# A change to a kernel

A Trainium2 kernel in raw Bass. Each change is traced through the code before it is run; then its result is given, and at the end why.

## The inputs

From the reference program:

~~~python
D_MODEL = 1024
BATCH = 1
SEQ = 256
DEPTH = 4
DEC_BATCH = 8
DEC_SEQ = 8
PAST_LEN = 1024
PAGE_SIZE = 128
N_HEADS = 16
HEAD_DIM = D_MODEL // N_HEADS
D_FF = 2816
RMS_EPS = 1e-6
ROPE_THETA = 10000.0
N_MIXERS = 4
LAYER_PATTERN = ('chunk_mlp', 'swa', 'short_conv', 'nsa')
CM_WIDTH = D_MODEL
CM_CHUNK = 128
CM_GROUPS = 4
SWA_KV_HEADS = 2
SWA_WINDOW = 128
SC_WIDTH = D_MODEL
SC_CONV_W = 3
NSA_KV_HEADS = 2
NSA_CMP_LEN = 32
NSA_CMP_STRIDE = 16
NSA_CMP_HIDDEN = 256
NSA_SEL_LEN = 64
NSA_SEL_TOP = 16
NSA_WINDOW = 128
NSA_Q_BLOCK_PROMPT = 64
NSA_Q_BLOCK_SAMPLE = 1
NEG_INF = -1e30
FORCE_SCORE = 1e9
kernel_name = 'hybrid_chunkmlp_swa_shortconv_nsa_decode_step'
_drawn_inputs = setup_inputs
def setup_inputs(seed: int = 0) -> dict:
    key = jax.random.key(seed)
    ks = iter(jax.random.split(key, 32))
    def nrm(shape, scale):
        return jax.random.normal(next(ks), shape, jnp.float32) * scale
    n_pages = PAST_LEN // PAGE_SIZE
    n_used = DEC_BATCH * n_pages
    n_pool = n_used + n_used // 4
    qd = N_HEADS * HEAD_DIM
    page_table = jax.random.permutation(next(ks), n_pool)[:n_used].reshape(DEC_BATCH, n_pages).astype(jnp.int32)
    return {
        'x_prompt': nrm((BATCH, SEQ, D_MODEL), 1.0),
        'x_sample': nrm((DEC_BATCH, DEC_SEQ, D_MODEL), 1.0),
        'cache_swa_kv': nrm((DEC_BATCH, SWA_WINDOW, 2, SWA_KV_HEADS, HEAD_DIM), 1.0),
        'state_conv': nrm((DEC_BATCH, SC_CONV_W - 1, SC_WIDTH), 1.0),
        'cache_nsa_kv': nrm((n_pool, PAGE_SIZE, 4, NSA_KV_HEADS, HEAD_DIM), 1.0),
        'cache_nsa_win_kv': nrm((DEC_BATCH, NSA_WINDOW, 2, NSA_KV_HEADS, HEAD_DIM), 1.0),
        'page_table': page_table,
        'norm_g': 1.0 + nrm((DEPTH, 3, D_MODEL), 0.05),
        'final_norm_g': 1.0 + nrm((D_MODEL,), 0.05),
        'ffn_in': nrm((DEPTH, 2, D_MODEL, 2 * D_FF), D_MODEL ** -0.5),
        'ffn_out': nrm((DEPTH, 2, D_FF, D_MODEL), D_FF ** -0.5),
        'cm_w_in': nrm((D_MODEL, 2 * CM_WIDTH), D_MODEL ** -0.5),
        'cm_norm_g': 1.0 + nrm((CM_WIDTH,), 0.05),
        'cm_w_s': nrm((CM_GROUPS, CM_CHUNK, CM_CHUNK), CM_CHUNK ** -0.5),
        'cm_b_s': 1.0 + nrm((CM_GROUPS, CM_CHUNK), 0.1),
        'cm_w_out': nrm((CM_WIDTH, D_MODEL), CM_WIDTH ** -0.5),
        'swa_w_qkv': nrm((D_MODEL, qd + 2 * SWA_KV_HEADS * HEAD_DIM), D_MODEL ** -0.5),
        'swa_sinks': nrm((N_HEADS,), 1.0),
        'swa_w_o': nrm((qd, D_MODEL), qd ** -0.5),
        'sc_w_in': nrm((D_MODEL, 3 * SC_WIDTH), D_MODEL ** -0.5),
        'sc_conv_w': nrm((SC_CONV_W, SC_WIDTH), SC_CONV_W ** -0.5),
        'sc_w_out': nrm((SC_WIDTH, D_MODEL), SC_WIDTH ** -0.5),
        'nsa_w_in': nrm((D_MODEL, qd + 6 * NSA_KV_HEADS * HEAD_DIM + 3 * N_HEADS), D_MODEL ** -0.5),
        'nsa_cmp_w1': nrm((2, NSA_CMP_LEN, HEAD_DIM, NSA_CMP_HIDDEN), (NSA_CMP_LEN * HEAD_DIM) ** -0.5),
        'nsa_cmp_pe': nrm((2, NSA_CMP_LEN, HEAD_DIM), 0.5),
        'nsa_cmp_w2': nrm((2, NSA_CMP_HIDDEN, HEAD_DIM), NSA_CMP_HIDDEN ** -0.5),
        'nsa_w_o': nrm((qd, D_MODEL), qd ** -0.5),
    }
def setup_inputs(seed=0):
    import zlib
    import numpy as np
    out = dict(_drawn_inputs(seed))
    spreads = {}
    factors = {}
    for name, (base, spread) in spreads.items():
        noise = np.random.default_rng([zlib.crc32(name.encode()), seed]).standard_normal(out[name].shape)
        drawn = base * np.exp(spread * noise) if base else spread * noise
        out[name] = jnp.asarray(drawn.astype(out[name].dtype))
    for name, factor in factors.items():
        out[name] = (out[name] * factor).astype(out[name].dtype)
    return out
~~~

## The kernel

This version passes the check below. Parts that the changes do not touch are left out, as marked.

~~~python
from contextlib import ExitStack
import numpy as np
import concourse.bass as bass
from concourse import mybir
F32 = mybir.dt.float32
F32R = mybir.dt.float32r
I32 = mybir.dt.int32
ACT = mybir.ActivationFunctionType
ALU = mybir.AluOpType
AX = mybir.AxisListType
P = 128
D = 1024
KT = D // P
NP_TOK = 256
NS_TOK = 64
T = NP_TOK + NS_TOK
# ... lines 17 to 21 left out
HD = 64
SCALE = HD ** -0.5
PAST = 1024
PAGE = 128
NPAGES = PAST // PAGE
# ... lines 27 to 31 left out
N_CMP_S = 63
PRIME = 4
def const_tables():
# ... lines 35 to 49 left out
    c["sin"] = np.tile(np.sin(ang), (4, 1)).astype(np.float32)
    i = np.arange(P)[:, None]
# ... lines 52 to 58 stand in the diff
    c["m_new"] = np.concatenate([np.where((k // NQ == b) & (k % NQ <= s), 0.0, NEG) for b in range(NB)], 1)
    ok = 16 * (np.arange(40)[None, :] - 8) + 31 <= i
# ... lines 61 to 71 left out
    at, cols, parts = 0, {}, []
# ... lines 73 to 82 left out
def program(nc, A, O, schedule):
    ctx = ExitStack()
    with ctx:
        def sem(name):
            return ctx.enter_context(nc.semaphore(name))
# ... lines 88 to 101 left out
        XH_AT = top[0]
        x_hi = sb("x_hi", [P, KT, T], F32R)
        XL_AT = top[0]
        x_lo = sb("x_lo", [P, KT, T], F32R)
        CONST_AT = top[0]
# ... lines 107 to 129 left out
        H_AT = top[0]
        h_hi = sb("h_hi", [P, FT, T], F32R)
        HL_AT = top[0]
        h_lo = sb("h_lo", [P, FT, T], F32R)
        END = top[0]
        bank = [ctx.enter_context(nc.psum_tensor(f"bank{i}", [P, 512], F32)) for i in range(8)]
# ... lines 136 to 157 left out
        def cst(name):
            a, n = COLS[name]
            return const[:, a:a + n]
# ... lines 161 to 236 left out
        def pe_half(pe, n, half, g, act_hi, act_lo, k0=0, k=KT, i=0, step=0, gstep=0, first=True, last=True,
# ... lines 238 to 243 left out
            for kk in range(k):
                if operand:
                    operand(kk)
                for w, a in ((w_hi, act_hi), (w_lo, act_hi), (w_hi, act_lo)):
                    mm = pe.matmul(acc, w[:, s, kk, :], a[:, k0 + kk, :],
# ... lines 249 to 438 left out
        for st in stages:
# ... lines 440 to 702 left out
        if kinds & {"swa", "nsa"}:
# ... lines 704 to 706 left out
            rope_ready = sem("rope_ready")
            rot_s, rot_c = gate_in, up
        n_rope = 0
        for st in stages:
            st["rope"] = n_rope
            n_rope += {"swa_in": 9, "nsa_in": 10}.get(st["kind"], 0)
        def flat1(a):
            return a.rearrange("p a n -> p (a n)")
        def turns_of(turns, c):
            return [(r, src, dst) for r, (tile, src, dst) in enumerate(turns) if tile // 2 == c]
        def pe_in_turning(pe, st, turns, between=None):
# ... lines 718 to 734 left out
        def dve_in_turning(dve, st, outs, turns, between=None):
            n0, g0 = st["n0"], st["g0"]
            def turned(c):
                for r, _, dst in turns_of(turns, c):
                    at = st["rope"] + r
                    dve.wait_ge(rot_turned, at + 1)
                    dve.wait_ge(rope_ready, at + 1)
                    dve.tensor_tensor(rot_s[:, r % 2, :], bank[5 + r % 2][:, 0:T], cst("sin"), ALU.mult).then_inc(rot_sin, 1)
                    dve.wait_ge(rot_sin, at + 3)
                    dve.wait_ge(rot_cos, at + 1)
                    dve.tensor_tensor(flat1(dst), rot_c[:, r % 2, :], rot_s[:, r % 2, :], ALU.add).then_inc(rope_ready, 1)
            dve_rstd(dve, st["norm"])
            for c in range(st["chunks"]):
                one = n0 + c in narrow
                for half in range(1 if one else 2):
                    dve_take3(dve, n0 + c, half, g0 + 2 * c + half, outs[2 * c + half], count=2 if one else 1)
                dve_split(dve, n0 + RAW + c)
                turned(c - 1)
                if between and c in between:
                    between[c]()
            turned(st["chunks"] - 1)
# ... lines 756 to 765 left out
        def queries(q, t, rows, grp=None):
# ... lines 767 to 793 left out
        KEYS = (2 * P, 4 * P, P + NS_TOK)
        if "swa" in kinds:
            area = Area()
            at_q = area("at_q", [P, KT, T])
# ... lines 798 to 805 stand in the diff
            at_qst = area("at_qst", [P, 3, P])
            at_vst = area("at_vst", [P, P])
            at_p = area("at_p", [P, 3, 512])
            at_pt = area("at_pt", [P, 3, 512])
            at_mx, at_neg, at_esk, at_es, at_sum, at_rec = (area("at_" + n, [P, 3, 2])
# ... lines 811 to 822 stand in the diff
            masked = sem("masked")
            at_step = [sem(f"at_step{u}") for u in range(3)]
# ... lines 825 to 829 left out
            pt_turned = sem("pt_turned")
            pt_copied = sem("pt_copied")
# ... lines 832 to 834 left out
            pool_primed += [q_staged]
            pe_primed += [s_ready, pt_turned, o_ready]
# ... lines 837 to 843 stand in the diff
                sp.dma_start(dst[:, :, :], A[name]).then_inc(swa_landed, 16)
            sp.dma_start(at_sink[:, :], A["sinks"]).then_inc(swa_landed, 16)
            sp.dma_start(O["swa_passed"], A["swa_old"][:, NQ:P, :]).then_inc(swa_passed, 16)
        def sp_swa_store(sp):
            sp.wait_ge(rope_ready, 2 + swa_st["rope"] + 9)
            sp.dma_start(O["swa_kv"], at_kv[:, :, :]).then_inc(mix_stored["swa"], 16)
        def pe_swa(pe, st):
            def turn_values():
                pe.wait_ge(evacuated, st["g0"] + 2)
                for c in range(3):
                    w = P if c < 2 else NS_TOK
# ... lines 855 to 869 stand in the diff
                mm.then_inc(s_ready, 1)
            def turn(V, u, r, k):
                pe.wait_ge(p_ready, V)
                if u < 2:
                    pe.wait_ge(p1_ready[u], r + 1)
                pe.wait_ge(pt_copied, V - 3)
                out = turned_bank[u]
                if u < 2:
                    for m in range(2 * (u + 1)):
                        tr = pe.transpose(out[:, P * m:P * m + P], at_p[:, u, P * m:P * m + P], cst("ident"))
                else:
                    pe.transpose(out[:, 0:P], at_p[:, u, 0:P], cst("ident"))
                    tr = pe.transpose(out[0:NS_TOK, P:2 * P], at_p[:, u, P:P + NS_TOK], cst("ident"))
                tr.then_inc(pt_turned, 1)
            def values(V, u, r, k):
                pe.wait_ge(pt_copied, V)
# ... lines 886 to 895 stand in the diff
                    mm = pe.matmul(out, at_vs[:, :], at_pt[0:NS_TOK, u, P:2 * P], start=False, stop=True)
                mm.then_inc(o_ready, 1)
            rounds(pe, SWA_ROUND, dict(scores=scores, turn=turn, values=values))
        def act_swa(act, st):
            act_std(act, st["norm"])
# ... lines 901 to 918 stand in the diff
                    act.activation(p, p, ACT.Exp, bias=at_neg[:, u, c:c + 1], scale=SCALE, accum_out=at_sum[:, u, c:c + 1])
                w = len(parts)
                act.activation(at_es[:, u, 0:w], at_esk[:, u, 0:w], ACT.Exp, scale=SCALE).then_inc(exp_ready, 1)
            def copies(V, u, r, k):
# ... lines 923 to 929 left out
                o.then_inc(pt_copied, 1)
            def outs(V, u, r, k):
# ... lines 932 to 934 left out
                else:
                    for grp in range(2):
                        o = act.activation(sample_rows(h_hi, grp, r), out_block(out_bank[u], grp), ACT.Copy)
                o.then_inc(o_hi, 1)
# ... lines 939 to 959 stand in the diff
            def stepped(u, r, m):
                dve.wait_ge(at_step[u], 5 * r + m)
# ... lines 962 to 965 left out
            def mask(V, u, r, k):
# ... lines 967 to 984 stand in the diff
                dve.tensor_tensor(at_mx[:, u, 0:w], at_mx[:, u, 0:w], sinks(u, r), ALU.max).then_inc(at_step[u], 1)
            def negate(V, u, r, k):
                w = 1 + (u < 2)
                stepped(u, r, 2)
                dve.tensor_tensor(at_esk[:, u, 0:w], sinks(u, r), at_mx[:, u, 0:w], ALU.subtract).then_inc(at_step[u], 1)
                dve.tensor_scalar(at_neg[:, u, 0:w], at_mx[:, u, 0:w], -SCALE, None, ALU.mult).then_inc(neg_ready, 1)
            def total(V, u, r, k):
                w = 1 + (u < 2)
                dve.wait_ge(exp_ready, V)
                dve.tensor_tensor(at_sum[:, u, 0:w], at_sum[:, u, 0:w], at_es[:, u, 0:w], ALU.add).then_inc(at_step[u], 1)
                stepped(u, r, 4)
                dve.reciprocal(at_rec[:, u, 0:w], at_sum[:, u, 0:w]).then_inc(at_step[u], 1)
# ... lines 997 to 1003 stand in the diff
                    o = dve.tensor_scalar(p, p, at_rec[:, u, 0:1], None, ALU.mult)
                o.then_inc(p_ready, 1)
            def remainder(V, u, r, k):
                dve.wait_ge(o_hi, V)
                if u < 2:
                    rows = slice(P * u, P * u + P)
# ... lines 1010 to 1017 left out
            dve.wait_ge(o_lo, PRIME + 24)
# ... lines 1019 to 1026 stand in the diff
                pool.wait_ge(s_ready, V - 3)
                if u < 2:
                    pool.tensor_copy(at_qst[:, u, :], queries(at_q, r, slice(P * u, P * u + P))).then_inc(q_staged, 1)
                else:
                    pool.tensor_tensor(at_qst[:, u, :].rearrange("p (g t s) -> p g t s", g=2, s=NQ), sample_queries(at_q, r),
                                       cst("bd").rearrange("p (g t s) -> p g t s", g=2, s=NQ), ALU.mult).then_inc(q_staged, 1)
            def stage_values(V, u, r, k):
                if u == 2:
                    pool.wait_ge(swa_landed, 48)
                    pool.wait_ge(o_ready, V - 3)
                    pool.tensor_copy(at_vst[:, :], flat1(at_vc[:, bass.ds(r, 1), :])).then_inc(vst_staged, 1)
            rounds(pool, SWA_ROUND, dict(scores=stage_queries, turn=stage_values))
        N_STRIDE = 8
        HROWS = 2 * N_CMP_P + 1
        n_pages = A["pool_cmp"].shape[0]
        if "nsa" in kinds:
# ... lines 1043 to 1076 left out
            r1, r2 = Space(H_AT + KT * T * 4, HL_AT), Space(HL_AT + KT * T * 4, END)
            xh, xl = Space(XH_AT, XL_AT), Space(XL_AT, CONST_AT)
            w1_space, r3 = Space(END, LIMIT), Space(END, LIMIT)
            n_q = r1("n_q", [P, KT, T])
            n_kv = r1("n_kv", [P, 6, T])
# ... lines 1082 to 1094 stand in the diff
            n_vst = xl("n_vst", [P, P])
            n_vcst = xl("n_vcst", [64, P])
            n_qss = xl("n_qss", [P, 2, P])
            n_vs = [xl(f"n_vs{a}", [NS_TOK, P]) for a in range(2)]
            n_mx, n_neg, n_sum, n_rec, n_fac = (up_space("n_" + s, [P, 3, 6]) for s in ("mx", "neg", "sum", "rec", "fac"))
# ... lines 1100 to 1106 left out
            n_p = r3("n_p", [P, 2, 1088])
            n_ps = r3("n_ps", [P, 1344])
            n_pts = r3("n_pts", [P, 1536])
            n_pt = gate_silu_space("n_pt", [P, 1152])
            n_sel = r3("n_sel", [P, 2, NPAGES, 2 * P])
            w1_landed = sem("w1_landed")
            win_landed = sem("win_landed")
# ... lines 1114 to 1120 stand in the diff
            nhid_gelu = sem("nhid_gelu")
            gates_ready = sem("gates_ready")
            nv_turned = sem("nv_turned")
# ... lines 1124 to 1130 stand in the diff
            nmasked = sem("nmasked")
            n_step = [sem(f"n_step{a}") for a in range(3)]
# ... lines 1133 to 1143 left out
            no_ready = sem("no_ready")
# ... lines 1145 to 1150 left out
        def stage_pages(engine, half, b):
            if half:
                engine.wait_ge(pair_lo_ready, 4 + b + 1)
            with engine.Fori(0, NPAGES) as r:
                pg = engine.value_load(pages[0:1, bass.ds(r + NPAGES * (4 * half + b), 1)], min_val=0, max_val=n_pages - 1)
# ... lines 1156 to 1182 left out
        def hidden_of(pe, unit, ht, out):
            kv = unit % 2
            hi, lo = pair_hi[unit % 2], pair_lo[unit % 2]
            for pp in range(16):
# ... lines 1187 to 1190 left out
                for w, a in ((w1_hi, hi), (w1_lo, hi), (w1_hi, lo)):
                    mm = pe.matmul(out, w[2 * kv + ht][:, pp, :], a[:, pp % 8, at], start=(pp == 0 and w is w1_hi and a is hi),
                                   stop=(pp == 15 and a is lo))
            return mm
        def pe_past(pe):
# ... lines 1196 to 1203 left out
            def keys(half):
                pe.wait_ge(hid_gelu, PRIME + 4 * half + 2)
                pe.wait_ge(cmp_kept, PRIME + 2 * half - 1)
                for k in range(4):
                    mm = pe.matmul(bank[6][:, 0:4 * N_CMP_S], w2z[:, 0, k // 2, k % 2, :], past_hid[:, k // 2, k % 2, :],
                                   start=(k == 0), stop=(k == 3))
                mm.then_inc(cmp_made, 1)
            def values(half):
                pe.wait_ge(hid_gelu, PRIME + 4 * half + 4)
                pe.wait_ge(cmp_kept, PRIME + 2 * half)
                for b in range(4):
                    for k in range(4):
                        mm = pe.matmul(bank[7][0:N_CMP_S, P * b:P * b + P],
# ... lines 1217 to 1222 left out
            for k in range(4):
                mm = pe.matmul(bank[6][:, k:k + 1], bias_part[:, k, :], one_col[:, :], start=True, stop=True)
# ... lines 1225 to 1321 left out
        def sp_nsa_store(sp):
# ... lines 1323 to 1326 left out
            with sp.Fori(0, NB // 2) as i:
                for u in range(2):
                    with sp.Fori(0, NPAGES) as r:
                        pg = sp.value_load(pages[0:1, bass.ds(r + 2 * NPAGES * i + NPAGES * u, 1)], min_val=0, max_val=n_pages - 1)
# ... lines 1331 to 1344 left out
        def pe_nsa(pe, st):
            hid_bank = (bank[7], bank[4])
            def hidden():
# ... lines 1348 to 1350 left out
                for kv in range(2):
                    for pp in range(16):
                        pairs = n_pairs[:, kv, :, :].rearrange("p g n -> p (g n)")[:, pp:pp + N_STRIDE * (HROWS - 1) + 1:N_STRIDE]
                        mm = pe.matmul(hid_bank[kv][0:HROWS, 0:256], pairs, w1_new[:, kv, pp, :], start=(pp == 0), stop=(pp == 15))
# ... lines 1355 to 1362 left out
            def lay():
# ... lines 1364 to 1372 left out
                for k in range(4):
                    mm = pe.matmul(bank[4][0:64, 0:P], n_hid_of(1, k), w2z[:, 1, k // 2, k % 2, :], start=(k == 0), stop=(k == 3))
                mm.then_inc(n_laid, 1)
            pe_in_turning(pe, st, nsa_turns, between={3: hidden, 4: turn_hidden, 5: lay})
            pe.wait_ge(rot_sin, 2 + st["rope"] + 10)
            for a in range(2):
                for c in range(3):
# ... lines 1380 to 1398 stand in the diff
                pe.matmul(bank[2][:, 0:64], turned, n_kv[:, 2, NP_TOK:T], start=True, stop=True)
                pe.matmul(bank[2][:, 64:128], turned, n_kv[:, 4, NP_TOK:T], start=True, stop=True)
                pe.matmul(bank[2][:, 128:256], turned, one(n_wk, r), start=True, stop=True)
                pe.matmul(bank[2][:, 256:256 + N_CMP_S], plain,
                          kcmp_s[:, bass.ds(r, 1), 0:N_CMP_S].rearrange("p a n -> p (a n)"), start=True, stop=True)
                pe.wait_ge(sel_landed[k], 8 * NPAGES * (r - k + 2))
                for a in range(2):
                    mm = pe.matmul(bank[a][:, :], turned, n_sel[:, k, 4 * a:4 * a + 4, 0:P], start=True, stop=True)
                mm.then_inc(ns_ready, 1)
# ... lines 1408 to 1411 left out
            def turn(V, u, r, k):
# ... lines 1413 to 1415 left out
                if u < 2:
# ... lines 1417 to 1419 left out
                    pe.transpose(bank[6][0:64, 0:P], n_p[:, u, 1024:1088], ident).then_inc(npt_turned, 1)
# ... lines 1421 to 1423 left out
                for m, (at, n) in enumerate(((1152, P), (1088, 64), (1024, 64), (1280, N_CMP_S))):
                    tr = pe.transpose(bank[6][0:n, P * m:P * m + P], n_ps[:, at:at + n], ident)
                tr.then_inc(npt_turned, 1)
# ... lines 1427 to 1445 stand in the diff
            return a[:, bass.ds(t, 1), :].rearrange("p a n -> p (a n)")
        def act_nsa(act, st):
# ... lines 1448 to 1455 left out
            for kv in range(2):
                act.wait_ge(nhid_ready, kv + 1)
                act.activation(n_hrow[:, kv, :], hid_bank[kv][0:HROWS, 0:256], ACT.Copy).then_inc(nhid_copied, 1)
# ... lines 1459 to 1466 left out
                                              ACT.Gelu_apprx_tanh, bias=cmp_bias[:, kv, ht:ht + 1])
                    g_op.then_inc(nhid_gelu, 1)
# ... lines 1469 to 1480 stand in the diff
            def exps(V, u, r, k):
# ... lines 1482 to 1490 stand in the diff
                    exp_of(n_ps[:, 1088:1280], u, 2)
                    e = exp_of(n_ps[:, 1280:1280 + N_CMP_S], u, 0)
                e.then_inc(nexp_ready, 1)
            def keep(V, u, r, k):
                act.wait_ge(ns_ready, V)
                act.wait_ge(npt_turned, V - 3)
                act.activation(n_ps[:, 0:512], bank[0][:, :], ACT.Copy)
                act.activation(n_ps[:, 512:1024], bank[1][:, :], ACT.Copy).then_inc(sel_kept, 1)
            def sel_exps(V, u, r, k):
                act.wait_ge(selneg_ready, r + 1)
                exp_of(n_ps[:, 0:1088], u, 1).then_inc(selexp_ready, 1)
            def copies(V, u, r, k):
                act.wait_ge(npt_turned, V)
                if u < 2:
                    act.wait_ge(no_ready, V - 1 - (u == 0))
# ... lines 1506 to 1508 left out
                    act.activation(n_pt[0:64, 1024:1152], bank[6][0:64, 0:P], ACT.Copy).then_inc(npt_copied, 1)
                    return
                act.wait_ge(no_ready, V - 3)
# ... lines 1512 to 1515 left out
                act.activation(n_pts[0:N_CMP_S, 1408:1536], bank[6][0:N_CMP_S, 3 * P:4 * P], ACT.Copy).then_inc(npt_copied, 1)
            def outs(V, u, r, k):
                act.wait_ge(no_ready, V)
# ... lines 1519 to 1525 left out
        def dve_nsa(dve, st):
            def pair_up():
                dve.wait_ge(evacuated, st["g0"] + 2)
                for e in range(2):
# ... lines 1530 to 1543 stand in the diff
                dve.tensor_copy(n_kcb[:, :], bank[7][:, 256:320]).then_inc(n_lay_step, 1)
                dve.tensor_copy(n_vcb[:, :], bank[4][0:64, 0:P]).then_inc(n_lay_step, 1)
                dve.tensor_tensor(n_srow[:, :, :], bank[7][:, 320:512].rearrange("p (k t) -> p k t", k=3),
                                  cst("tok_of").rearrange("p (k t) -> p k t", k=1).broadcast_to([P, 3, NS_TOK]), ALU.mult)\
                    .then_inc(n_lay_step, 1)
                dve.wait_ge(n_lay_step, 4)
# ... lines 1550 to 1562 stand in the diff
                dve.wait_ge(ns_ready, V)
                dve.wait_ge(npt_turned, V - 3)
                if u == 2:
                    m = cst("m_new").rearrange("p (b k) -> p b k", b=NB)[:, bass.ds(r, 1), :].broadcast_to([P, 2, NS_TOK])
                    dve.tensor_tensor(n_ps[:, 1024:1152].rearrange("p (a k) -> p a k", a=2),
                                      bank[2][:, 0:128].rearrange("p (a k) -> p a k", a=2), m, ALU.add)
# ... lines 1569 to 1581 stand in the diff
            def maxima(V, u, r, k):
                dve.wait_ge(nmasked, V)
                if u == 2:
                    dve.tensor_reduce(n_mx[:, u, 0:1], n_ps[:, 1280:1280 + N_CMP_S], AX.X, ALU.max)
# ... lines 1586 to 1593 stand in the diff
                stepped(u, r, 1)
                cols = slice(0, 6) if u < 2 else slice(0, 3, 2)
                dve.tensor_scalar(n_neg[:, u, cols], n_mx[:, u, cols], -SCALE, None, ALU.mult).then_inc(nneg_ready, 1)
# ... lines 1597 to 1600 left out
            def gate(V, u, r, k):
                stepped(u, r, 2)
                g = n_gt[:, u, :].rearrange("p (k g t) -> p k g t", k=3, g=2)[:, :, :, bass.ds(r, 1)].rearrange("p k g t -> p k (g t)")
                dve.tensor_tensor(n_fac[:, u, :].rearrange("p (k g) -> p k g", k=3), n_rec[:, u, :].rearrange("p (k g) -> p k g", k=3),
                                  g, ALU.mult).then_inc(n_step[u], 1)
            def scale(V, u, r, k):
                if u == 2:
                    stepped(u, r, 11)
                    dve.wait_ge(imp_ready, r + 1)
                    for col, at, n in ((0, 1280, N_CMP_S), (2, 1088, 192), (1, 0, 1088)):
                        p = n_ps[:, at:at + n]
                        o = dve.tensor_scalar(p, p, n_fac[:, u, col:col + 1], None, ALU.mult)
                    o.then_inc(np_ready[u], 1)
# ... lines 1614 to 1623 stand in the diff
                                                 in1=cst("ok_cmp")[:, 8 - 8 * u:40 - 8 * u], op0=ALU.mult, op1=ALU.mult)
                o.then_inc(np_ready[u], 1)
            def remainder(V, u, r, k):
                dve.wait_ge(no_hi, V)
                if u < 2:
                    rows = slice(P * u, P * u + P)
# ... lines 1630 to 1635 left out
            def block_probs(V, u, r, k):
                stepped(u, r, 2)
                p = n_ps[:, 1280:1280 + N_CMP_S]
                dve.tensor_scalar(p, p, n_rec[:, u, 0:1], None, ALU.mult).then_inc(pc_ready, 1)
            def block_scores(V, u, r, k):
# ... lines 1641 to 1644 left out
                dve.tensor_tensor(n_imp[:, 0:14], n_imp[:, 0:14], bank[4][:, 7:60:4], ALU.add).then_inc(n_step[u], 1)
# ... lines 1646 to 1655 left out
            def select(V, u, r, k):
# ... lines 1657 to 1662 left out
                dve.tensor_reduce(n_mx[:, u, 1:2], n_ps[:, 0:1088], AX.X, ALU.max).then_inc(n_step[u], 1)
                stepped(u, r, 10)
                dve.tensor_scalar(n_neg[:, u, 1:2], n_mx[:, u, 1:2], -SCALE, None, ALU.mult).then_inc(selneg_ready, 1)
            def sel_inverse(V, u, r, k):
                dve.wait_ge(no_ready, V - 3)
# ... lines 1668 to 1672 left out
                dve.tensor_tensor(n_fac[:, u, 1:3], n_rec[:, u, 1:3],
                                  n_sg[:, bass.ds(r, 1), 1:3].rearrange("p a k -> p (a k)"), ALU.mult).then_inc(n_step[u], 1)
# ... lines 1675 to 1677 left out
            dve.wait_ge(no_lo, PRIME + 24)
            dve.nop().then_inc(mixer_ready, KT)
# ... lines 1680 to 1687 stand in the diff
            def stage_queries(V, u, r, k):
                pool.wait_ge(ns_ready, V - 3)
                if u < 2:
                    rows = slice(P * u, P * u + P)
                    pool.tensor_copy(n_qst[:, u, 0, :], queries(n_q, r, rows))
                    pool.tensor_copy(n_qst[:, u, 1, :], queries(n_qr, r, rows)).then_inc(nq_staged, 1)
# ... lines 1694 to 1699 left out
            def stage_values(V, u, r, k):
                if u == 2:
                    pool.wait_ge(win_landed, 32)
                    pool.wait_ge(no_ready, V - 3)
                    pool.tensor_copy(n_vst[:, :], one(n_wv, r)).then_inc(nv_staged, 1)
# ... lines 1705 to 1893 left out
    for grp in range(2):
# ... lines 1895 to 1917 left out
    return tuple(np.ascontiguousarray(a) for a in out)
# ... lines 1919 to 1928 left out
~~~

## The check

Each version is built for the chip and then run in the instruction-level simulator with its race detector on. The run must end, and the outputs must be finite and agree with the reference within bounds. A version can fail by a data race, a semaphore race, a deadlock, NaN or inf, wrong values, a read of memory that it has not written, or a refusal by the build. The simulator fills memory that was never written with NaN and refuses most reads of bytes that still belong to an earlier tile.

## Change 1, to the kernel above

~~~diff
--- before.py
+++ after.py
@@ -52,7 +52,7 @@
     j = np.arange(P)[None, :]
     causal = np.where(j <= i, 0.0, NEG)
     prev = np.where(j >= i, 0.0, NEG)
-    c["m_band"] = np.concatenate([prev, prev, causal, causal], 1)
+    c["m_band"] = np.concatenate([prev, causal], 1)
     s = np.arange(P)[:, None] % NQ
     c["m_old"] = np.where(j >= s, 0.0, NEG)
     k = np.arange(NS_TOK)[None, :]
@@ -798,8 +798,7 @@
             at_kv = area("at_kv", [P, 2, T])
             swa_turns = [(0, at_kv[:, 0:1, :], at_kv[:, 0:1, :])]
             swa_turns += [(2 + t, at_q[:, t:t + 1, :], at_q[:, t:t + 1, :]) for t in range(KT)]
-            at_kbd = area("at_kbd", [P, 2, 2, P])
-            at_vbd = area("at_vbd", [P, 2, 2, P])
+            at_vt = area("at_vt", [P, 2, P])
             at_vs = area("at_vs", [NS_TOK, P])
             at_kc = area("at_kc", [P, NB, P])
             at_vc = area("at_vc", [P, NB, P])
@@ -811,12 +810,11 @@
                                                             for n in ("mx", "neg", "esk", "es", "sum", "rec"))
             at_sink = area("at_sink", [P, 17])
             at_sink8 = area("at_sink8", [P, 17])
-            score_bank, turned_bank, out_bank = (bank[0:3], [bank[3], bank[5], bank[6]], [bank[7], bank[4], bank[7]])
+            turned_bank, out_bank = [bank[3], bank[5], bank[6]], [bank[7], bank[4], bank[7]]
             swa_landed = sem("swa_landed")
             swa_passed = sem("swa_passed")
-            kbd_ready = sem("kbd_ready")
             v_turned = sem("v_turned")
-            vbd_ready = sem("vbd_ready")
+            vt_ready = sem("vt_ready")
             sink_ready = sem("sink_ready")
             q_staged = sem("q_staged")
             s_ready = sem("s_ready")
@@ -837,7 +835,9 @@
             dve_primed += [masked, neg_ready, p_ready, o_lo]
             act_primed += [exp_ready, pt_copied, o_hi]
         def groups(u):
-            return at_p[:, u, 0:KEYS[u]].rearrange("p (k g j) -> p g k j", g=2, j=P)
+            return at_p[:, u, 0:KEYS[u]].rearrange("p (g j) -> p g j", g=2)
+        def scores_at(u, grp):
+            return bank[grp][:, P * u:P * u + P * (u + 1)]
         def sp_swa_load(sp):
             sp.wait_ge(evacuated, swa_st["g0"])
             for dst, name in ((at_kc, "swa_k"), (at_vc, "swa_v")):
@@ -855,15 +855,16 @@
                     tr = pe.transpose(bank[7][0:w, P * c:P * c + P], at_kv[:, 1, P * c:P * c + w], cst("ident"))
                 tr.then_inc(v_turned, 1)
             pe_in_turning(pe, st, swa_turns, between={1: turn_values})
-            pe.wait_ge(kbd_ready, 5)
             pe.wait_ge(swa_landed, 48)
-            pe.wait_ge(vbd_ready, 3)
+            pe.wait_ge(vt_ready, 2)
             def scores(V, u, r, k):
                 pe.wait_ge(q_staged, V)
                 pe.wait_ge(masked, V - 3)
-                out, q = score_bank[u], at_qst[:, u, :]
-                if u < 2:
-                    mm = pe.matmul(out[:, 0:KEYS[u]], q, at_kbd[:, 0:u + 1, :, :], start=True, stop=True)
+                out, q = bank[2], at_qst[:, u, :]
+                if u < 2:
+                    for grp in range(2):
+                        rows = slice(HD * grp, HD * grp + HD)
+                        mm = pe.matmul(scores_at(u, grp), at_qst[rows, u, :], at_kv[rows, 0, 0:P * (u + 1)], start=True, stop=True)
                 else:
                     pe.matmul(out[:, 0:P], q, flat1(at_kc[:, bass.ds(r, 1), :]), start=True, stop=True)
                     mm = pe.matmul(out[:, P:P + NS_TOK], q, at_kv[:, 0, NP_TOK:T], start=True, stop=True)
@@ -886,10 +887,11 @@
                 pe.wait_ge(o_lo, V - (1, 2, 2)[u])
                 out = out_bank[u][:, 0:P]
                 if u < 2:
-                    n = 2 * (u + 1)
-                    for m in range(n):
-                        mm = pe.matmul(out, at_vbd[:, m // 2, m % 2, :], at_pt[:, u, P * m:P * m + P],
-                                       start=(m == 0), stop=(m == n - 1))
+                    for c in range(u + 1):
+                        for grp in range(2):
+                            rows, m = slice(HD * grp, HD * grp + HD), (u + 1) * grp + c
+                            mm = pe.matmul(out[rows, :], at_vt[:, c, rows], at_pt[:, u, P * m:P * m + P],
+                                           start=(c == 0), stop=(c == u))
                 else:
                     pe.wait_ge(vst_staged, r + 1)
                     pe.matmul(out, at_vst[:, :], at_pt[:, u, 0:P], start=True, stop=False)
@@ -901,18 +903,14 @@
             for c in range(3):
                 act_split(act, st["n0"] + RAW + c)
             act.wait_ge(v_turned, 1)
-            act.wait_ge(kbd_ready, 3)
-            vt = bank[7][:, 0:2 * P].rearrange("p (c g d) -> p c g d", c=2, g=2)
-            for grp in range(2):
-                act.activation(at_vbd[:, :, grp, HD * grp:HD * grp + HD], vt[:, :, grp, :], ACT.Copy).then_inc(vbd_ready, 1)
-            act.activation(at_vs[:, :], bank[7][0:NS_TOK, 2 * P:3 * P], ACT.Copy).then_inc(vbd_ready, 1)
+            act.activation(at_vt[:, :, :], bank[7][:, 0:2 * P].rearrange("p (c n) -> p c n", c=2), ACT.Copy).then_inc(vt_ready, 1)
+            act.activation(at_vs[:, :], bank[7][0:NS_TOK, 2 * P:3 * P], ACT.Copy).then_inc(vt_ready, 1)
             for c in range(3, st["chunks"]):
                 act_split(act, st["n0"] + RAW + c)
             def exps(V, u, r, k):
                 act.wait_ge(neg_ready, V)
                 if u < 2:
-                    pg = at_p[:, u, 0:KEYS[u]].rearrange("p (k g j) -> p k g j", g=2, j=P)
-                    parts = [pg[:, :, grp, :] for grp in range(2)]
+                    parts = [groups(u)[:, grp, :] for grp in range(2)]
                 else:
                     parts = [at_p[:, u, 0:KEYS[u]]]
                 for c, p in enumerate(parts):
@@ -939,21 +937,13 @@
             def scale(V, u, r, k):
                 if u < 2:
                     act.wait_ge(at_step[u], 5 * r + 5)
-                    p = groups(u)[:, 1, :, :]
+                    p = groups(u)[:, 1, :]
                     act.activation(p, p, ACT.Copy, scale=at_rec[:, u, 1:2]).then_inc(p1_ready[u], 1)
             rounds(act, SWA_ROUND, dict(exps=exps, copies=copies, outs=outs, scale=scale))
         def out_block(b, grp):
             return b[HD * grp:HD * grp + HD, HD * grp:HD * grp + HD].rearrange("p (t s) -> p t s", s=NQ)
         def dve_swa(dve, st):
-            def lay_keys():
-                dve.wait_ge(rope_ready, 2 + st["rope"] + 1)
-                dve.wait_ge(kbd_ready, 3)
-                for grp in range(2):
-                    rows = slice(HD * grp, HD * grp + HD)
-                    dve.tensor_copy(at_kbd[rows, :, grp, :], at_kv[rows, 0, 0:NP_TOK].rearrange("p (c j) -> p c j", c=2))\
-                        .then_inc(kbd_ready, 1)
-            dve_in_turning(dve, st, [at_kv[:, t:t + 1, :] for t in range(2)] + [at_q[:, t:t + 1, :] for t in range(KT)], swa_turns,
-                           between={2: lay_keys})
+            dve_in_turning(dve, st, [at_kv[:, t:t + 1, :] for t in range(2)] + [at_q[:, t:t + 1, :] for t in range(KT)], swa_turns)
             dve.wait_ge(swa_landed, 48)
             dve.tensor_scalar(at_sink8[:, :], at_sink[:, :], 1.0 / SCALE, None, ALU.mult).then_inc(sink_ready, 1)
             dve.wait_ge(sink_ready, 1)
@@ -967,18 +957,18 @@
                 dve.wait_ge(s_ready, V)
                 dve.wait_ge(pt_turned, V - 3)
                 if u < 2:
-                    m = dve.tensor_tensor(at_p[:, u, 0:KEYS[u]], score_bank[u][:, 0:KEYS[u]],
-                                          cst("m_band")[:, 4 * P - KEYS[u]:4 * P], ALU.add)
+                    for grp in range(2):
+                        m = dve.tensor_tensor(groups(u)[:, grp, :], scores_at(u, grp), cst("m_band")[:, P - P * u:2 * P], ALU.add)
                 else:
-                    dve.tensor_tensor(at_p[:, u, 0:P], score_bank[u][:, 0:P], cst("m_old"), ALU.add)
+                    dve.tensor_tensor(at_p[:, u, 0:P], bank[2][:, 0:P], cst("m_old"), ALU.add)
                     new = cst("m_new").rearrange("p (b k) -> p b k", b=NB)[:, bass.ds(r, 1), :]
-                    m = dve.tensor_tensor(at_p[:, u, P:P + NS_TOK], score_bank[u][:, P:P + NS_TOK], flat1(new), ALU.add)
+                    m = dve.tensor_tensor(at_p[:, u, P:P + NS_TOK], bank[2][:, P:P + NS_TOK], flat1(new), ALU.add)
                 m.then_inc(masked, 1)
             def maxima(V, u, r, k):
                 w = 1 + (u < 2)
                 dve.wait_ge(masked, V)
                 if u < 2:
-                    dve.tensor_reduce(at_mx[:, u, :], groups(u), AX.XY, ALU.max).then_inc(at_step[u], 1)
+                    dve.tensor_reduce(at_mx[:, u, :], groups(u), AX.X, ALU.max).then_inc(at_step[u], 1)
                 else:
                     dve.tensor_reduce(at_mx[:, u, 0:1], at_p[:, u, 0:KEYS[u]], AX.X, ALU.max).then_inc(at_step[u], 1)
                 stepped(u, r, 1)
@@ -997,7 +987,7 @@
             def scale(V, u, r, k):
                 stepped(u, r, 5)
                 if u < 2:
-                    p = groups(u)[:, 0, :, :]
+                    p = groups(u)[:, 0, :]
                     o = dve.tensor_scalar(p, p, at_rec[:, u, 0:1], None, ALU.mult)
                 else:
                     p = at_p[:, u, 0:KEYS[u]]
@@ -1019,8 +1009,6 @@
             dve.nop().then_inc(mixer_ready, KT)
         def pool_swa(pool, st):
             pool.wait_ge(evacuated, st["g0"])
-            pool.memset(at_kbd[:, :, :, :], 0.0).then_inc(kbd_ready, 1)
-            pool.memset(at_vbd[:, :, :, :], 0.0).then_inc(kbd_ready, 2)
             pool_turns(pool, st, swa_turns)
             pool.wait_ge(rope_ready, 2 + st["rope"] + 9)
             def stage_queries(V, u, r, k):
@@ -1082,13 +1070,12 @@
             n_qr = r2("n_qr", [P, KT, T])
             nsa_turns = [(t, n_kv[:, t:t + 1, :], n_kv[:, t:t + 1, :]) for t in (2, 4)]
             nsa_turns += [(KT + t, n_q[:, t:t + 1, :], n_qr[:, t:t + 1, :]) for t in range(KT)]
-            n_kbd = [r2(f"n_kbd{a}", [P, 2, 2, P]) for a in range(2)]
             n_gates = r2("n_gates", [P, 1, T])
             n_gt = r2("n_gt", [P, 2, 48])
             n_kcb = r2("n_kcb", [P, 64])
             n_vcb = r2("n_vcb", [64, P])
             n_sg = r2("n_sg", [P, NB, 3])
-            n_vbd = [xh(f"n_vbd{a}", [P, 2, 2, P]) for a in range(2)]
+            n_vt = [xh(f"n_vt{a}", [P, 2, P]) for a in range(2)]
             n_wk = xh("n_wk", [P, NB, P])
             n_qst = xh("n_qst", [P, 2, 2, P])
             n_wv = xl("n_wv", [P, NB, P])
@@ -1114,7 +1101,6 @@
             sel_landed = [sem(f"sel_landed{s}") for s in range(2)]
             pairs_ready = sem("pairs_ready")
             hid_clear = sem("hid_clear")
-            lay_clear = sem("lay_clear")
             nhid_ready = sem("nhid_ready")
             nhid_copied = sem("nhid_copied")
             nhid_turned = sem("nhid_turned")
@@ -1124,7 +1110,6 @@
             nv_ready = sem("nv_ready")
             n_laid = sem("n_laid")
             n_lay_step = sem("n_lay_step")
-            nk_ready = sem("nk_ready")
             nq_staged = sem("nq_staged")
             nv_staged = sem("nv_staged")
             ns_ready = sem("ns_ready")
@@ -1380,19 +1365,21 @@
                     w = P if c < 2 else NS_TOK
                     tr = pe.transpose(bank[5 + a][0:w, P * c:P * c + P], n_kv[:, 3 + 2 * a, P * c:P * c + w], cst("ident"))
             tr.then_inc(nv_turned, 1)
-            pe.wait_ge(nk_ready, 4)
             pe.wait_ge(n_lay_step, 5)
-            pe.wait_ge(nv_ready, 6)
+            pe.wait_ge(nv_ready, 4)
             def scores(V, u, r, k):
                 pe.wait_ge(nq_staged, V)
                 pe.wait_ge(nmasked, V - 1)
                 if u < 2:
                     if u == 0:
                         pe.wait_ge(sel_kept, PRIME + r)
-                    plain, turned, n = n_qst[:, u, 0, :], n_qst[:, u, 1, :], 2 * P * (u + 1)
+                    n = P * (u + 1)
                     for a in range(2):
-                        pe.matmul(bank[a][:, 0:n], turned, n_kbd[a][:, 0:u + 1, :, :], start=True, stop=True)
-                    pe.matmul(bank[2][:, 0:64], plain, n_kcb[:, :], start=True, stop=True).then_inc(ns_ready, 1)
+                        for grp in range(2):
+                            rows = slice(HD * grp, HD * grp + HD)
+                            pe.matmul(bank[grp][:, n * a:n * a + n], n_qst[rows, u, 1, :], n_kv[rows, 2 + 2 * a, 0:n],
+                                      start=True, stop=True)
+                    pe.matmul(bank[2][:, 0:64], n_qst[:, u, 0, :], n_kcb[:, :], start=True, stop=True).then_inc(ns_ready, 1)
                     return
                 plain, turned = n_qss[:, 0, :], n_qss[:, 1, :]
                 pe.wait_ge(win_landed, 32)
@@ -1427,19 +1414,27 @@
             def values(V, u, r, k):
                 pe.wait_ge(npt_copied, V)
                 pe.wait_ge(no_lo, V - 1)
-                if u < 2:
-                    terms = [(n_vbd[a][:, m // 2, m % 2, :], n_pt[:, 512 * a + P * m:512 * a + P * m + P])
-                             for a in range(2) for m in range(2 * (u + 1))]
-                    terms.append((n_vcb[:, :], n_pt[0:64, 1024:1152]))
-                else:
-                    pe.wait_ge(nv_staged, r + 1)
-                    terms = [(n_sel[:, k, m, P:2 * P], n_pts[:, P * m:P * m + P]) for m in range(NPAGES)]
-                    terms += [(n_vst[:, :], n_pts[:, 1024:1152]), (n_vs[1][:, :], n_pts[0:64, 1152:1280]),
-                              (n_vs[0][:, :], n_pts[0:64, 1280:1408]), (n_vcst[0:N_CMP_S, :], n_pts[0:N_CMP_S, 1408:1536])]
+                out = bank[7][:, 0:P]
+                if u < 2:
+                    pe.matmul(out, n_vcb[:, :], n_pt[0:64, 1024:1152], start=True, stop=False)
+                    for a in range(2):
+                        for c in range(u + 1):
+                            for grp in range(2):
+                                rows, m = slice(HD * grp, HD * grp + HD), (u + 1) * grp + c
+                                mm = pe.matmul(out[rows, :], n_vt[a][:, c, rows], n_pt[:, 512 * a + P * m:512 * a + P * m + P],
+                                               start=False, stop=(a == 1 and c == u))
+                    mm.then_inc(no_ready, 1)
+                    return
+                pe.wait_ge(nv_staged, r + 1)
+                terms = [(n_sel[:, k, m, P:2 * P], n_pts[:, P * m:P * m + P]) for m in range(NPAGES)]
+                terms += [(n_vst[:, :], n_pts[:, 1024:1152]), (n_vs[1][:, :], n_pts[0:64, 1152:1280]),
+                          (n_vs[0][:, :], n_pts[0:64, 1280:1408]), (n_vcst[0:N_CMP_S, :], n_pts[0:N_CMP_S, 1408:1536])]
                 for m, (v, p) in enumerate(terms):
-                    mm = pe.matmul(bank[7][:, 0:P], v, p, start=(m == 0), stop=(m == len(terms) - 1))
+                    mm = pe.matmul(out, v, p, start=(m == 0), stop=(m == len(terms) - 1))
                 mm.then_inc(no_ready, 1)
             rounds(pe, NSA_ROUND, dict(scores=scores, importance=importance, turn=turn, values=values))
+        def n_groups(u, a):
+            return n_p[:, u, 512 * a:512 * a + 2 * P * (u + 1)].rearrange("p (g j) -> p g j", g=2)
         def n_hid_of(kv, k):
             return n_hid[:, kv, k // 2, 64 * (k % 2):64 * (k % 2) + 64]
         def one(a, t):
@@ -1469,12 +1464,9 @@
             for c in range(5, 8):
                 act_split(act, st["n0"] + RAW + c)
             act.wait_ge(nv_turned, 1)
-            act.wait_ge(lay_clear, 4)
             act.wait_ge(evacuated, st["g0"] + st["groups"])
             for a in range(2):
-                vt = bank[5 + a][:, 0:2 * P].rearrange("p (c g d) -> p c g d", c=2, g=2)
-                for grp in range(2):
-                    act.activation(n_vbd[a][:, :, grp, HD * grp:HD * grp + HD], vt[:, :, grp, :], ACT.Copy).then_inc(nv_ready, 1)
+                act.activation(n_vt[a][:, :, :], bank[5 + a][:, 0:2 * P].rearrange("p (c n) -> p c n", c=2), ACT.Copy).then_inc(nv_ready, 1)
                 act.activation(n_vs[a][:, :], bank[5 + a][0:NS_TOK, 2 * P:3 * P], ACT.Copy).then_inc(nv_ready, 1)
             def exp_of(p, u, col):
                 return act.activation(p, p, ACT.Exp, bias=n_neg[:, u, col:col + 1], scale=SCALE, accum_out=n_sum[:, u, col:col + 1])
@@ -1482,9 +1474,8 @@
                 act.wait_ge(nneg_ready, V - PRIME)
                 if u < 2:
                     for a in range(2):
-                        pg = n_p[:, u, 512 * a:512 * a + 2 * P * (u + 1)].rearrange("p (k g j) -> p k g j", g=2, j=P)
                         for grp in range(2):
-                            exp_of(pg[:, :, grp, :], u, 2 * (a + 1) + grp)
+                            exp_of(n_groups(u, a)[:, grp, :], u, 2 * (a + 1) + grp)
                     for grp in range(2):
                         e = exp_of(n_p[:, u, 1024 + 32 * grp:1056 + 32 * grp], u, grp)
                 else:
@@ -1530,14 +1521,6 @@
                     for grp in range(2):
                         dve.tensor_copy(n_pairs[HD * e:HD * e + HD, :, grp, :], n_kv[HD * grp:HD * grp + HD, 0:2, e:NP_TOK:2])\
                             .then_inc(pairs_ready, 1)
-            def lay_keys():
-                dve.wait_ge(rope_ready, 2 + st["rope"] + 2)
-                dve.wait_ge(lay_clear, 2)
-                for a in range(2):
-                    for grp in range(2):
-                        rows = slice(HD * grp, HD * grp + HD)
-                        dve.tensor_copy(n_kbd[a][rows, :, grp, :], n_kv[rows, 2 + 2 * a, 0:NP_TOK].rearrange("p (c j) -> p c j", c=2))\
-                            .then_inc(nk_ready, 1)
             def lay():
                 dve.wait_ge(n_laid, 1)
                 dve.tensor_copy(n_gt[:, :, :], bank[7][:, 0:2 * P].rearrange("p (c n) -> p c n", c=2)[:, :, 0:48]).then_inc(n_lay_step, 1)
@@ -1550,13 +1533,11 @@
                 dve.tensor_reduce(n_sg[:, :, :], n_srow[:, :, :].rearrange("p k (b s) -> p b k s", s=NQ), AX.X, ALU.add)\
                     .then_inc(n_lay_step, 1)
             dve_in_turning(dve, st, [n_kv[:, t:t + 1, :] for t in range(6)] + [n_gates[:, :, :], None]
-                           + [n_q[:, t:t + 1, :] for t in range(KT)], nsa_turns, between={1: pair_up, 4: lay_keys, 6: lay})
+                           + [n_q[:, t:t + 1, :] for t in range(KT)], nsa_turns, between={1: pair_up, 6: lay})
             dve.wait_ge(evacuated, st["g0"] + st["groups"])
-            for a in range(2):
-                dve.memset(n_vbd[a][:, :, :, :], 0.0).then_inc(lay_clear, 1)
             dve.wait_ge(n_lay_step, 5)
             dve.wait_ge(rope_ready, 2 + st["rope"] + 10)
-            causal = cst("m_band")[:, 2 * P:4 * P]
+            band = cst("m_band")
             def stepped(u, r, m):
                 dve.wait_ge(n_step[u], (3, 3, 11)[u] * r + m)
             def mask(V, u, r, k):
@@ -1569,13 +1550,14 @@
                     dve.tensor_tensor(n_ps[:, 1152:1280], bank[2][:, 128:256], cst("m_old"), ALU.add)
                     dve.tensor_copy(n_ps[:, 1280:1280 + N_CMP_S], bank[2][:, 256:256 + N_CMP_S]).then_inc(nmasked, 1)
                     return
-                if u:
-                    dve.tensor_copy(n_p[:, u, 0:256], bank[0][:, 0:256])
-                    dve.tensor_tensor(n_p[:, u, 256:512], bank[0][:, 256:512], causal, ALU.add)
-                    dve.tensor_tensor(n_p[:, u, 512:1024], bank[1][:, :], cst("m_band"), ALU.add)
-                else:
+                n = P * (u + 1)
+                for grp in range(2):
                     for a in range(2):
-                        dve.tensor_tensor(n_p[:, u, 512 * a:512 * a + 256], bank[a][:, 0:256], causal, ALU.add)
+                        if u and not a:
+                            dve.tensor_copy(n_groups(u, a)[:, grp, 0:P], bank[grp][:, 0:P])
+                            dve.tensor_tensor(n_groups(u, a)[:, grp, P:n], bank[grp][:, P:n], band[:, P:2 * P], ALU.add)
+                        else:
+                            dve.tensor_tensor(n_groups(u, a)[:, grp, :], bank[grp][:, n * a:n * a + n], band[:, P - P * u:2 * P], ALU.add)
                 seen = cst("m_cmp")[:, 8 - 8 * u:40 - 8 * u].rearrange("p (g n) -> p g n", g=1).broadcast_to([P, 2, 32])
                 dve.tensor_tensor(n_p[:, u, 1024:1088].rearrange("p (g n) -> p g n", g=2),
                                   bank[2][:, 0:64].rearrange("p (g n) -> p g n", g=2), seen, ALU.add).then_inc(nmasked, 1)
@@ -1586,8 +1568,7 @@
                     dve.tensor_reduce(n_mx[:, u, 2:3], n_ps[:, 1088:1280], AX.X, ALU.max).then_inc(n_step[u], 1)
                     return
                 for a in range(2):
-                    pg = n_p[:, u, 512 * a:512 * a + 2 * P * (u + 1)].rearrange("p (k g j) -> p g k j", g=2, j=P)
-                    dve.tensor_reduce(n_mx[:, u, 2 * a + 2:2 * a + 4], pg, AX.XY, ALU.max)
+                    dve.tensor_reduce(n_mx[:, u, 2 * a + 2:2 * a + 4], n_groups(u, a), AX.X, ALU.max)
                 dve.tensor_reduce(n_mx[:, u, 0:2], n_p[:, u, 1024:1088].rearrange("p (g n) -> p g n", g=2), AX.X, ALU.max)\
                     .then_inc(n_step[u], 1)
             def negate(V, u, r, k):
@@ -1614,10 +1595,9 @@
                     return
                 stepped(u, r, 3)
                 for a in range(2):
-                    pg = n_p[:, u, 512 * a:512 * a + 2 * P * (u + 1)].rearrange("p (k g j) -> p k g j", g=2, j=P)
                     for grp in range(2):
-                        col = 2 * (a + 1) + grp
-                        dve.tensor_scalar(pg[:, :, grp, :], pg[:, :, grp, :], n_fac[:, u, col:col + 1], None, ALU.mult)
+                        col, pg = 2 * (a + 1) + grp, n_groups(u, a)[:, grp, :]
+                        dve.tensor_scalar(pg, pg, n_fac[:, u, col:col + 1], None, ALU.mult)
                 for grp in range(2):
                     pc = n_p[:, u, 1024 + 32 * grp:1056 + 32 * grp]
                     o = dve.scalar_tensor_tensor(out=pc, in0=pc, scalar=n_fac[:, u, grp:grp + 1],
@@ -1680,8 +1660,6 @@
         def pool_nsa(pool, st):
             pool.wait_ge(evacuated, st["g0"])
             pool.memset(n_hid[:, :, :, :], 0.0).then_inc(hid_clear, 1)
-            for a in range(2):
-                pool.memset(n_kbd[a][:, :, :, :], 0.0).then_inc(lay_clear, 1)
             pool_turns(pool, st, nsa_turns)
             pool.wait_ge(evacuated, st["g0"] + st["groups"])
             pool.wait_ge(rope_ready, 2 + st["rope"] + 10)
~~~

### Trace

1. The hunks, in order.
- `m_band` shrinks from 4P to 2P columns, `[prev, causal]`.
- SWA drops `at_kbd`, `at_vbd`, `kbd_ready`, `vbd_ready` and `score_bank`. It adds `at_vt` and `vt_ready`.
- `groups(u)` becomes group-major, and `scores_at(u, grp)` gives `bank[grp]`, columns P*u to P*u+P*(u+1).
- PE `scores` for u<2 issues two K=64 matmuls, and u=2 moves to `bank[2]`. `values` uses 64-column value slices into row halves of the out bank.
- ACT evacuates whole `at_vt`. The exps and `scale` index groups. DVE loses `lay_keys`, and `mask` and `maxima` change form. Pool loses its memsets.
- NSA drops `n_kbd`, `n_vbd`, `lay_clear` and `nk_ready`, and adds `n_vt`. Scores go to `bank[grp]`, columns n*a. `values` starts with the `n_vcb` term. Masks, maxima and scales use `n_groups`.

2. Are the masks and layouts consistent? For u=0, `cst("m_band")[:, P:2*P]` is causal. For u=1, 0:256 is prev then causal. `groups(1)` splits 512 columns into two runs of 256, so group 1 with key chunk c sits at P*(2+c). `turn` transposes P*m for m=0..3, and `values` uses m=(u+1)*grp+c: 0, 2, 1, 3. These agree. For u=0, m=grp over 256 columns. `tensor_reduce` over AX.X of [P,2,n] gives [P,2]. The numbers agree.

3. Who orders `at_kv` before the new PE reads? The removed `pe.wait_ge(kbd_ready, 5)` carried the rotated key. PE now waits on `q_staged`, and Pool stages queries only after `pool.wait_ge(rope_ready, 2 + st["rope"] + 9)`, which covers key turn 0. The chain runs key rotation on DVE, `rope_ready`, Pool, `q_staged`, PE. Both operands start at partition HD*grp, 0 or 64, in step with each other. This holds.

4. Is `at_vt` written over live data or read early? ACT waits `v_turned` 1, and PE raises it only after `evacuated` g0+2, later than the g0 that guarded the memsets. The two ACT copies raise `vt_ready` to 2, and PE waits for 2. Every column of `at_vt` is written, so no zero fill is needed.

5. Does SWA `values` accumulate properly? For u=1, grp 0 writes partitions 0:64 with start at c=0, and grp 1 writes 64:128 with its own start. The Trainium skill's PSUM page gives the zero region as bank times written quadrants, so grp 1's start at quadrants 2 and 3 leaves grp 0's bits alone. The contraction is K=128, so both are column tiles of one row span, and column tiles may share a bank. Query columns are all 128, and partition half grp holds that group's head. That is what the zero-padded form produced.

6. NSA `values`: `n_vcb` with start=True covers 128 partitions and clears and sets all bits; the later halves add with start=False. For u=0 the stops fall at a=1, c=0 for both groups. `mm` is the last of them, and matmuls complete in program order. `npt_copied` V covers `n_pt`, the 1024:1152 block being the last copy. Nothing is lost.

7. NSA readiness: `nv_ready` receives two per a, four in all, matching the wait. `lay_clear` had ordered ACT behind DVE's memset only; ACT still waits `evacuated` g0+groups before writing `n_vt` in the x_hi space. `n_kv` tiles 2 and 4 are rotated before Pool passes `rope_ready` +10, hence before `nq_staged`. `n_lay_step` 5 remains.

8. NSA score banks: for u=1, n=256, so `bank[grp]` holds a=0 at 0:256 and a=1 at 256:512. The second start clears bits, not data. Row tile 0 always goes to bank 0 and row tile 64 to bank 1, so the concurrent row tiles do not share a bank. PE waits `nmasked` V-1, so DVE has finished reading the previous unit. For u=0, `sel_kept` covers ACT's read of banks 0 and 1. `mask` reads match these offsets, including the unmasked copy 0:P for u=1, a=0. Closed.

9. SWA score banks: what orders DVE's reads of banks 0 and 1 against the next unit's matmuls? Before, u=0, 1, 2 used banks 0, 1, 2, and `pe.wait_ge(masked, V - 3)` protected a bank reused only three units later. Now u=0 writes columns 0:128 of banks 0 and 1, and u=1 writes 128:384 of the same two. The wait is still V-3.

10. First trips. Let V be the value for u=1, r=0, and V-1 that for u=0, r=0. PE finishes u=0 and raises `s_ready` to V-1. DVE passes `dve.wait_ge(s_ready, V)` for its unit and starts `tensor_tensor(groups(0)[:, 0, :], bank[0][:, 0:128], ...)`, then the same from bank 1. For u=1 PE needs `q_staged` V and `masked` V-3. Pool's staging for V needs `s_ready` V-3. With priming these are satisfied without the mask of V-1. PE may therefore write bank 0, 128:384, while DVE reads bank 0, 0:128, on all four quadrants. At a middle trip at r=4, too, `masked` V-3 is unit u=1 of r=3, and says nothing about u=0 of r=4.

11. Could another PE wait close it? `turn` waits `p_ready` for its own V, and p_ready of V-1 would imply the mask. That helps only if `turn` of u=0 comes between the scores of u=0 and u=1 in `SWA_ROUND`, whose definition is left out. The three-deep V-3 waits throughout point to scores issued ahead of turns. In the reverse pair, u=0 of the next round against the mask of u=1 is V-2, also not covered by V-3.

12. Does disjointness of columns save it? The bytes are disjoint, so values alone would be right. The skill's PSUM page states that a TensorE write and a VectorE read in one bank and quadrant collide even at different addresses, and that guarding must be by bank and quadrant. That is the situation here. The out banks are guarded that way, `o_lo` V-1 and V-2 where units share bank 7.

13. Weighing: layouts, values, readiness chains and NSA guards close. The remaining finding is the SWA sharing of banks 0 and 1 between u=0 and u=1 under a wait three units back. No deadlock or unwritten read was found. The forecast is a PSUM bank conflict between PE's scores and DVE's mask; the doubt lies in the unseen `SWA_ROUND` order.

Verdict before the run: it fails with a data race (chance of passing: 30 in 100).

### Result

The version failed with a data race.

~~~text
PsumBankConflict: PSUM bank conflict (core 0): DVE READ(bank0) and the earlier PE WRITE(bank0) both use PSUM bank 0, partitions 0-31, and nothing orders them: the earlier instruction is PE instruction #6065 and engine DVE is only synchronized with PE instructions through #6064.
Prior Instruction I-4650 :  PE Matmult wait:S[masked]>=3 out=[dt.float32@bank0_set+128:[[512, 128], [1, 256]]] in=[dt.float32@at_kv_93_set:[[640, 64], [1, 256]], dt.float32@at_qst_98_set+128:[[384, 64], [1, 128]]] start_tensor_calc=True stop_tensor_calc=True tile_size=(64, 128) tile_position=(0, 0) 
Current Instruction I-14014 : DVE TensorTensor wait:S[pt_turned]>=2 out=[dt.float32@at_p_100_set:[[1536, 128], [1, 128]]] in=[dt.float32@bank0_set:[[512, 128], [1, 128]], dt.float32@const_55_set+1152:[[2849, 128], [1, 128]]] op=AluOpType.add 
~~~

## Trying a fix

Steps 9 and 10 found it: PE #6065 is the u=1 write at `bank0+128` under `masked>=3`; DVE's read is u=0's. The repair restores `bank[u]`, keeping V-3, and makes each unit's second row tile wait for its first. `masked` V-1 might deadlock in the unseen `SWA_ROUND`.

~~~diff
--- before.py
+++ after.py
@@ -816,4 +816,5 @@
             v_turned = sem("v_turned")
             vt_ready = sem("vt_ready")
+            half_scored = sem("half_scored")
             sink_ready = sem("sink_ready")
             q_staged = sem("q_staged")
@@ -838,5 +839,5 @@
             return at_p[:, u, 0:KEYS[u]].rearrange("p (g j) -> p g j", g=2)
         def scores_at(u, grp):
-            return bank[grp][:, P * u:P * u + P * (u + 1)]
+            return bank[u][:, P * (u + 1) * grp:P * (u + 1) * (grp + 1)]
         def sp_swa_load(sp):
             sp.wait_ge(evacuated, swa_st["g0"])
@@ -865,7 +866,11 @@
                     for grp in range(2):
                         rows = slice(HD * grp, HD * grp + HD)
+                        if grp:
+                            pe.wait_ge(half_scored, V - PRIME)
                         mm = pe.matmul(scores_at(u, grp), at_qst[rows, u, :], at_kv[rows, 0, 0:P * (u + 1)], start=True, stop=True)
+                        if not grp:
+                            mm.then_inc(half_scored, 1)
                 else:
-                    pe.matmul(out[:, 0:P], q, flat1(at_kc[:, bass.ds(r, 1), :]), start=True, stop=True)
+                    pe.matmul(out[:, 0:P], q, flat1(at_kc[:, bass.ds(r, 1), :]), start=True, stop=True).then_inc(half_scored, 1)
                     mm = pe.matmul(out[:, P:P + NS_TOK], q, at_kv[:, 0, NP_TOK:T], start=True, stop=True)
                 mm.then_inc(s_ready, 1)
~~~

Units 0, 1 and 2 again own banks 0, 1 and 2, so `masked` V-3 covers each reuse. Unit 1 fills exactly 512 columns. `half_scored` rises once per unit, also for u=2, so it reaches V - PRIME after the first matmul and cannot deadlock on another engine. The added risks are one more semaphore and a later fault in the SWA values or the NSA part that this stop hid. Chance of passing: 77 in 100.

The patched version passed the check.

The run confirms that one score bank per unit under `masked` V-3 removes the conflict, and it shows no second fault; the patched version was not run on a chip. The patch cures the fault. `half_scored` gives up the overlap of a unit's two row tiles, and no run tested that wait alone. The K=64 products and unpadded keys stay. That `masked` V-1 might deadlock is a guess at the left-out `SWA_ROUND`.

## Why change 1 failed

The rule that decides is in the Trainium skill's PSUM page: accesses of two engines are guarded by bank and quadrant, so disjoint columns do not help. Before the change each u had its own score bank, reused three units later, which V-3 matched.

The same page holds that two TensorE writes from different row tiles of one tiling mode may not meet in one bank and quadrant either, so with both groups in `bank[u]` the second needs a wait for the first or an explicit drain.

By that page, a TensorE write overlapping a VectorE read in one bank and quadrant raises `PSUM_COLLISION` and can return wrong data, so a chip is exposed too (not run).

The trace in hindsight. The forecast was right, and by the real cause: steps 9, 10 and 12 decide the case, and for the first trips they hold.

At least two statements are false. Step 1 says that "u=2 moves to `bank[2]`", but `score_bank` was `bank[0:3]`, so u=2 was on bank 2 already. Step 7: "`lay_clear` had ordered ACT behind DVE's memset only". ACT waited for 4, made of two Pool memsets of `n_kbd` and two DVE memsets of `n_vbd`. The closing of that step stands, since both buffers are gone.

Step 11 rested on the left-out `SWA_ROUND` and inferred that scores run ahead of turns. The message settles what matters: nothing orders the u=1 matmul with the u=0 mask. The reverse pair, V-2, was not reported; the patched version separates those banks too.

To carry over. When a change moves two pipelined units into one PSUM bank on the same quadrants, recount each engine's wait against the other engines' last accesses there, in units back, even where the columns are disjoint.
